# A change to a kernel

A Trainium2 kernel in raw Bass. Each change is traced through the code before it is run; then its result is given, and at the end why.

## The inputs

From the reference program:

~~~python
D_MODEL = 1024
BATCH = 1
SEQ = 512
DEPTH = 2
CHUNK = 64
Q_BLOCK = 128
HEAD_DIM = 64
D_MIX = D_MODEL
A_HEADS = 6
A_LEFT_CHUNKS = 8
A_REL_MAX = 128
A_NUM_REL = CHUNK + A_REL_MAX
B_HEADS = 5
IDX_HEADS = 8
IDX_DIM = 32
TOPK_MAX = 256
C_HEADS = 5
C_Q_RANK = 384
C_KV_RANK = 256
C_NOPE = 64
C_ROPE = 32
C_V = 64
D_FF = 2816
ROPE_THETA = 10000.0
EPS = 1e-6
NEG = -1e30
A_W = A_HEADS * HEAD_DIM
B_W = B_HEADS * HEAD_DIM
C_W = C_HEADS * C_V
IN_SIZES = (A_W, A_W, A_W, B_W, B_W, B_W, IDX_HEADS * IDX_DIM, IDX_DIM, IDX_HEADS,
            C_Q_RANK, C_KV_RANK, C_ROPE)
D_IN = 3 * A_W + 3 * B_W + IDX_HEADS * IDX_DIM + IDX_DIM + IDX_HEADS + C_Q_RANK + C_KV_RANK + C_ROPE
DEPTH_2 = 1
N_MEM = 256
FOX_HEADS = D_MODEL // HEAD_DIM
FOX_W = FOX_HEADS * HEAD_DIM
SB_HEADS = D_MODEL // HEAD_DIM
SB_W = SB_HEADS * HEAD_DIM
LRU_W = D_MODEL
LRU_BLOCKS = D_MODEL // HEAD_DIM
LRU_BW = LRU_W // LRU_BLOCKS
LRU_CONV = 4
LRU_C = 8.0
MEM_HEADS = 4
MEM_W = MEM_HEADS * MEM_HD
def setup_inputs(seed=0):
    out = dict(first_inputs(seed))
    for name, value in second_inputs(seed + 1).items():
        if name != "x":
            out[name + "_2"] = value
    return out
def setup_inputs(seed=0):
    import zlib
    import numpy as np
    out = dict(_drawn_inputs(seed))
    spreads = {}
    factors = {'ffn1_norm': 3.017,
     'mix_norm': 2.918,
     'a_rel_bias': 4.658,
     'c_q_norm': 8.0,
     'c_kv_norm': 8.0,
     'ffn2_norm': 3.848,
     'attn_norm_g_2': 6.161,
     'mem_norm_g_2': 8.0,
     'fox_q_norm_g_2': 8.0,
     'fox_k_norm_g_2': 8.0,
     'lru_conv_b_2': 4.781,
     'lru_b_a_2': 46.94,
     'lru_b_x_2': 40.879,
     'mem_q_norm_g_2': 8.0,
     'mem_k_norm_g_2': 8.0,
     'b_gate_2': 29.943,
     'ffn_norm_g_2': 14.202,
     'ffn_conv_b_2': 40.447}
    for name, (base, spread) in spreads.items():
        noise = np.random.default_rng([zlib.crc32(name.encode()), seed]).standard_normal(out[name].shape)
        drawn = base * np.exp(spread * noise) if base else spread * noise
        out[name] = __import__('jax').numpy.asarray(drawn.astype(out[name].dtype))
    for name, factor in factors.items():
        out[name] = (out[name] * factor).astype(out[name].dtype)
    return out
~~~

## The kernel

This version passes the check below. Parts that the changes do not touch are left out, as marked.

~~~python
from contextlib import ExitStack
import numpy as np
import concourse.bass as bass
from concourse import mybir
F32 = mybir.dt.float32
F32R = mybir.dt.float32r
ACT = mybir.ActivationFunctionType
ALU = mybir.AluOpType
P = 128
S = 512
D = 1024
KT = D // P
TT = S // P
# ... lines 14 to 21 left out
RING = 4
# ... lines 23 to 33 left out
U_FFN = U_GU + U_DN
U_MIX = U_FFN
N_MIX = 25
N_FIRST = 6
U_UQ = U_MIX + N_MIX
U_UKV = U_UQ + 2
U_WOA = U_UKV + 2
# ... lines 41 to 65 left out
def build(nc, A, out):
# ... lines 67 to 84 left out
    RAW = sb("w_raw", [P, RING, D])
# ... lines 86 to 114 left out
    B = [nc.alloc_psum_tensor(f"bank{i}", [P, S], F32) for i in range(8)]
# ... lines 116 to 154 left out
    def slot(c):
        return c % RING
    def raw_tile(c, kt, width):
        return RAW[:, slot(c), 0:kt * width].rearrange("p (k c) -> p k c", k=kt)
    def load(sp, q, c, dst, src):
        sp.wait_ge(w_used, q * RING + (c + 1))
        pass_wait(sp)
        sp.dma_start(dst, src).then_inc(raw_in[slot(c)], 16)
# ... lines 163 to 165 left out
    def hi(act, q, c):
        if isinstance(q, int) and q * RING + c >= UNITS:
            return
        act.wait_ge(raw_in[slot(c)], q * 16 + 16 * (c // RING + 1))
        w = UNIT_WIDTH.get(c, D)
        act.activation(WH[:, slot(c), 0:w], RAW[:, slot(c), 0:w], ACT.Copy).then_inc(w_hi, 1)
# ... lines 172 to 196 left out
    def norm_act_parts(act, src, n, width, dim, t0, n0, ready, stat_bank, dst=None):
# ... lines 198 to 229 left out
    def norm_dve_parts(dve, src, n, width, gain, t0, n0, bc_bank, dst=None):
# ... lines 231 to 253 left out
    def norm_pool(pool, n, t0, dst, width=S):
# ... lines 255 to 263 left out
    def normed(e, n0, k):
        e.wait_ge(nm_lo_odd if k % 2 else nm_lo_even, n0 * (KT // 2) + (k // 2 + 1))
    def h_parts():
        return (lambda k: HH[:, k, :]), (lambda k: HL[:, k, :])
# ... lines 268 to 275 left out
    def down_sp(sp, q, c, wd):
        def rows(qq, cc, k):
            load(sp, qq, cc, RAW[:, slot(cc), :], wd[bass.ds(k, P), :])
# ... lines 279 to 451 left out
    CQH = g("c_q_hi", 42, [P, 3, S], F32R)
    CQL = g("c_q_lo", 48, [P, 3, S], F32R)
    CKH = g("c_kv_hi", 54, [P, 2, S], F32R)
    CKL = g("c_kv_lo", 58, [P, 2, S], F32R)
# ... lines 456 to 488 left out
    pj_ev = sem("projection_read")
    post_mm = sem("post_mm")
    post_done = sem("post_done")
    rope_in = sem("rope_in")
    kr_done = sem("c_rope_key_copied")
# ... lines 494 to 507 left out
    smax_done = sem("scores_masked")
# ... lines 509 to 514 left out
    hv_done = sem("head_values_used")
# ... lines 516 to 518 left out
    y_lo = sem("y_lo")
    def item(unit, kind, dst, M=P, kt=KT, col=0, stride=P, scale=1.0, rows=None, cos=0, units=1, computed=None,
             shared=False, scaled_rows=None):
        computed = computed or (rows.stop if rows else M)
        def columns(w, c, k):
            tile = w[:, slot(c + (k if units == 2 else 0)), :]
            a = k * stride + col
            return tile[:, a:a + computed]
        return dict(unit=unit, kind=kind, dst=dst, M=M, kt=kt, columns=columns, scale=scale, units=units,
                    rows=rows or slice(0, M), cos=cos, computed=computed, shared=shared, scaled_rows=scaled_rows)
# ... lines 529 to 532 left out
    def a_group(g_, unit):
        return [item(unit, "copy", QA[:, g_, :], scale=CHUNK ** -0.5), item(unit + 1, "copy", KA[:, g_, :]),
                item(unit + 2, "v", VA[:, :, g_ * P:(g_ + 1) * P])]
    first_items = (
        [item(0, "rope", IKT[0:32, :], M=32, cos=2, computed=40),
         item(0, "v", VB[:, :, 320:328], M=8, rows=slice(32, 40), shared=True)]
        + [item(1 + t, "rope", IQT[:, t, :], scale=32 ** -0.5, cos=2) for t in range(2)]
        + a_group(0, 3))
    second_items = (
# ... lines 542 to 547 left out
        + [item(16 + t, "v", VB[:, :, t * P:(t + 1) * P]) for t in range(2)]
        + [item(18, "v", VB[:, :, 256:320], M=64, computed=96),
           item(18, "rope_in_place", KC[64:96, 0, :], M=96, rows=slice(64, 96), cos=2, shared=True)])
    c_scale = 96 ** -0.5
    c_items = (
        [item(h // 3, "rope_in_place", QC[0:96, h, :], M=96, kt=3, col=(h % 3) * 96, stride=288 if h < 3 else 192,
              scale=c_scale, rows=slice(64, 96), cos=2) for h in range(5)]
# ... lines 555 to 560 stand in the diff
    def unit_starts(items, s):
        return s == 0 or items[s]["unit"] != items[s - 1]["unit"]
    def unit_ends(items, s):
        return s == len(items) - 1 or items[s]["unit"] != items[s + 1]["unit"]
    def alone(items, s):
        return unit_starts(items, s) and unit_ends(items, s) and items[s]["units"] == 1
    def banked(items, s):
        return sum(1 for t in range(s + 1) if not alone(items, t) and not items[t]["shared"])
    N_M1, N_M2 = banked(first_items, len(first_items) - 1), banked(second_items, len(second_items) - 1)
    N_MM = N_M1 + N_M2 + banked(c_items, len(c_items) - 1)
    class Banks:
        def __init__(self, proj, post, stat=None):
            self.proj, self.post, self.stat_bank = proj, post, stat
        def acc(self, items, s):
            at = s - 1 if items[s]["shared"] else s
            return B[self.proj[at % len(self.proj)]]
        def acc_free(self, items, s):
            last = s - len(self.proj)
            return last + 1 if 0 <= last and last + 1 < s and items[last + 1]["shared"] else last
        def out(self, r):
            return B[self.post[r % len(self.post)]]
        def stat(self, hn, r, n):
# ... lines 583 to 588 stand in the diff
    FIRST = Banks((0, 1, 2, 3), (4, 6))
    def project_pe(*args, **kw):
        for _ in project_pe_parts(*args, **kw):
            pass
    def project_act(*args, **kw):
        for _ in project_act_parts(*args, **kw):
            pass
    def project_dve(*args, **kw):
        for _ in project_dve_parts(*args, **kw):
            pass
    def project_pe_parts(pe, q, c, items, p0, r0, xh, xl, ready=None, width=S, hn0=0, post_ready=None, hook=None,
                         banks=ALONE, thirds=False, third_hook=None):
        r = -1
        todo = {}
        for s in range(len(items) + 2):
            if hook:
                hook(pe, s)
            if s < len(items):
                x = items[s]
                if unit_starts(items, s):
                    split_ready(pe, q, c + x["unit"] + x["units"] - 1)
                if not x["shared"]:
                    pe.wait_ge(pj_ev, p0 + (banks.acc_free(items, s) + 5))
                    for k in range(x["kt"]):
                        if thirds and k in (3, 6):
                            yield
                        if third_hook and k % 3 == 0:
                            third_hook(pe, 3 * s + k // 3)
                        if ready and s == 0:
                            ready(pe, k)
                        last = product3(pe, banks.acc(items, s)[0:x["computed"], 0:width],
                                        x["columns"](WH, c + x["unit"], k), x["columns"](WL, c + x["unit"], k),
                                        xh(k, s), xl(k, s), k == 0, k == x["kt"] - 1)
                    last.then_inc(w_used if alone(items, s) else pj_mm, 1)
# ... lines 623 to 629 stand in the diff
                rr, hn, nc_ = todo[s - 2]
                pe.wait_ge(hn_rr, hn + 1)
                pe.wait_ge(post_done, r0 + (rr + 3 - len(banks.post)))
                for t in range(width // P):
                    src = RR[:, rr % 2, t:t + 1].to_broadcast([P, P]) if nc_ == 1 else TMP[:, t * P:(t + 1) * P]
                    last = pe.transpose(banks.out(rr)[:, t * P:(t + 1) * P], src, c_block(C_ID))
                last.then_inc(post_mm, 1)
            if 1 <= s <= len(items) and items[s - 1]["kind"] not in ("copy", "skip"):
# ... lines 638 to 642 left out
                pe.wait_ge(pj_ev, p0 + (s + 4))
                if x["kind"] == "hnorm":
                    hn = hn0 + x["hn"]
                    todo[s - 1] = (r, hn, x["nc"])
                    stat = banks.stat(x["hn"], r, width // P * x["nc"])
                    if banks.stat_bank is None:
                        pe.wait_ge(post_done, r0 + (r + 3 - len(banks.post)))
# ... lines 650 to 656 left out
                    yield
                    continue
                pe.wait_ge(post_done, r0 + (r + 3 - len(banks.post)))
                pass_wait(pe)
                bank = banks.out(r)
# ... lines 662 to 670 left out
                last.then_inc(post_mm, 1)
            yield
    def project_act_parts(act, q, c, items, p0, r0, width=S, hn0=0, hook=None, m0=0, banks=ALONE, third_hook=None):
        act.drain()
        r = -1
        for s in range(len(items) + (2 if hook else 1)):
# ... lines 677 to 683 stand in the diff
            if s < len(items):
                x = items[s]
                if unit_starts(items, s):
                    hi(act, q, c + x["unit"] + AHEAD)
                M = x["M"]
                src = banks.acc(items, s)[x["rows"] if in_ring(x) else slice(0, M), 0:width]
                if alone(items, s):
                    act.wait_ge(w_used, q * RING + (c + x["unit"] + 5))
                elif not x["shared"]:
                    act.wait_ge(pj_mm, m0 + banked(items, s))
# ... lines 694 to 696 left out
                if in_ring(x):
                    act.wait_ge(post_done, r0 + (r + 1))
                    dst = T[x["rows"], r % 2, 0:width]
                elif dst.shape[0] < M:
                    src = banks.acc(items, s)[x["rows"], 0:width]
                if "free" in x and not in_ring(x):
                    act.wait_ge(*x["free"])
                if "sqb" in x:
                    act.wait_ge(hn_st, hn0 + (x["hn"] + len(x["pair"])))
                    act.activation(dst, src, ACT.Copy, scale=x["scale"])
                    act.activation(SG[:, x["sqb"], 0:width], src, ACT.Square).then_inc(pj_ev, 1)
                else:
                    act.activation(dst, src, ACT.Copy, scale=x["scale"]).then_inc(pj_ev, 1)
                if unit_ends(items, s) and x["units"] == 2:
                    hi(act, q, c + x["unit"] + 1 + AHEAD)
            if 1 <= s <= len(items) and items[s - 1]["kind"] == "hnorm":
                x = items[s - 1]
                n = width // P * x["nc"]
                act.wait_ge(hn_st, hn0 + x["hn"] + 3)
                rr = r_of(items, s - 1)
                act.activation(RS[:, rr % 2, 0:n], banks.stat(x["hn"], rr, n), ACT.Sqrt,
                               bias=EPSC[:, 0:1], scale=1.0 / x["dim"]).then_inc(hn_rt, 1)
            yield
    def r_of(items, s):
        return sum(1 for y in items[:s] if y["kind"] not in ("copy", "skip"))
# ... lines 722 to 730 stand in the diff
                lo(dve, q, c + items[s]["unit"] + AHEAD)
            if s >= 2 and items[s - 2]["kind"] == "hnorm":
                x = items[s - 2]
                r = r_of(items, s - 2)
                dve.wait_ge(post_mm, r0 + (r + 1))
                for dst in x["pair"]:
                    last = dve.scalar_tensor_tensor(dst[0], dst[0], dst[1], banks.out(r)[:, 0:width], ALU.mult,
                                                    ALU.mult)
                last.then_inc(post_done, 1)
            if 1 <= s <= len(items) and items[s - 1]["kind"] not in ("copy", "skip"):
# ... lines 741 to 743 left out
                if x["kind"] == "hnorm":
                    n = width // P * x["nc"]
                    dve.wait_ge(hn_rt, hn0 + x["hn"] + 1)
# ... lines 747 to 752 left out
                    yield
                    continue
                dve.wait_ge(post_mm, r0 + (r + 1))
                bank = banks.out(r)
                if x["kind"] == "v":
                    if "free" in x:
                        dve.wait_ge(*x["free"])
                    dve.tensor_copy(x["dst"], bank[:, 0:width // P * M].rearrange("p (t m) -> p t m", m=M)
                                    ).then_inc(post_done, 1)
                    if s < len(items):
                        second_unit(dve, q, c, items, s)
                    yield
# ... lines 765 to 775 left out
                last.then_inc(post_done, 1)
# ... lines 777 to 779 left out
            yield
    def woven(n_a, n_b, a, b):
        for i in range(n_a):
            for _ in range((i + 1) * n_b // n_a - i * n_b // n_a):
                next(b, None)
            next(a, None)
        for _ in a:
            pass
        for _ in b:
            pass
    def mix_sp(sp, l, q, w_in, w_uq, w_ukv, w_out):
        for t in range(N_MIX):
            load_cols(sp, q, U_MIX + t, w_in, t * P)
        for t, (h, m) in enumerate(((0, 3), (3, 2))):
            load(sp, q, U_UQ + t, raw_tile(U_UQ + t, 3, m * 96),
# ... lines 795 to 805 stand in the diff
    score_steps = [(i, h) for i in range(1, TT) for h in range(8)]
    N_SC = len(score_steps)
    SC_EACH = 3
    def relu_tile(x):
        return CSC[x // 2 % 2][:, :] if x % 2 else SG[:, x // 2 % 2, :]
    def score_pe(pe, x0, x, ready):
        if x == 0:
# ... lines 813 to 841 left out
    def select_rounds(dve):
        for i in range(1, TT):
# ... lines 844 to 847 left out
            for _ in range(P // 8):
# ... lines 849 to 852 left out
                yield
            dve.tensor_scalar(score, score, TAKEN / 1.5, NEG, ALU.is_gt, ALU.mult)
            dve.drain()
    def step(i, width, qk, mask, v, out, group, kts=None):
        return dict(i=i, width=width, qk=qk, mask=mask, v=v, out=out, group=group, kts=width // P)
    def head_steps(q, k, half, mask, group, bank, extra=None):
        steps = []
        for i in range(TT):
            w = (i + 1) * P
            cols = slice(i * P, w)
            steps.append(dict(i=i, width=w, q=(q[0][:, cols], q[1][:, cols]), k=(k[0][:, 0:w], k[1][:, 0:w]),
# ... lines 864 to 868 left out
    def v_halves(tile, at=slice(0, 3, 2)):
# ... lines 870 to 874 left out
    a_steps, a_jobs = [], []
    for g_ in range(3):
        for half in range(2):
            rows = half_rows(half)
            a_steps += head_steps((QH[rows, g_ % 2, :], QAL[rows, g_, :]), (KH[rows, g_ % 2, :], KAL[rows, g_, :]),
                                  half, lambda i, w, half=half: BM[:, half, S - w:S], g_, 3)
        a_jobs += [[(QA[:, g_, :], QH[:, g_ % 2, :], QAL[:, g_, :])], [(KA[:, g_, :], KH[:, g_ % 2, :], KAL[:, g_, :])],
# ... lines 882 to 893 left out
    cb_steps, cb_jobs = [], []
    for n, (h0_, h1_) in enumerate(((1, 2), (3, 4))):
        cb_steps += c_head(h0_, 0, 0, n, 3 + n) + c_head(h1_, 1, 1, n, 3 + n)
        both = slice(h0_, h0_ + 2)
        cb_jobs += [[(QC[0:96, both, :], QH2[n][0:96, :, :], QCL[0:96, both, :])],
# ... lines 899 to 901 left out
    cb_jobs += [[(QC[0:96, 0, :], QH2[0][0:96, 0, :], QCL[0:96, 0, :]), (QB[0:64, 2, :], QH2[0][0:64, 1, :], QBL[0:64, 2, :])],
# ... lines 903 to 905 left out
    for n in range(2):
        slot_ = (3 + n) % 2
        cb_steps += b_head(2 * n, 0, 0, slot_, 6 + n) + b_head(2 * n + 1, 1, 0, slot_, 6 + n)
        cb_jobs += [[(QB[:, n, :], QH2[slot_][:, 0, :], QBL[:, n, :])],
                    [(KB_[:, n, :], KH2[slot_][:, 0, :], KBL[:, n, :])], v_job(VB[:, :, n * P:(n + 1) * P])]
    y_tile_of_group = [0, 1, 2, 6, 7, 5, 3, 4]
    N_STEPS = len(a_steps) + len(cb_steps)
    HEADS, JOBS = N_STEPS // TT, len(a_jobs) + len(cb_jobs)
# ... lines 914 to 918 left out
    class Places:
        def __init__(self, scores, turned, n_turned, probs, parts=None, late=False):
# ... lines 921 to 923 left out
            self.rounds = self.used - TT + 2
        def block(self, part, x):
            tile = self.parts[part]
            at = x["i"] * P
            return tile[:, at:at + (x["i"] + 1) * KEY_STRIDE].rearrange("p (k c) -> p k c", c=KEY_STRIDE)[:, :, 0:P]
        def keys(self, part, kt):
            return self.parts[part][:, kt * KEY_STRIDE + kt * P:kt * KEY_STRIDE + S]
    WITH_PROJECTIONS = Places(lambda n, w: B[n % 2][:, 0:w], lambda m, a, b: B[2 + 2 * (m % 2)][:, a:b], 2,
                              lambda m, w: (GU[:, 0, 0:w], GU[:, 1, 0:w], PROB2[:, 0:w], PROB3[:, 0:w])[m % 4], PT_X)
    IN_CB = Places(lambda n, w: B[n % 2][:, 0:w], lambda m, a, b: B[(2, 3, 6)[m % 3]][:, a:b], 3,
                   lambda m, w: (SG[:, 0, 0:w], SG[:, 1, 0:w], TMP[:, 0:w], T[:, 0, 0:w])[m % 4], PT_CB)
    def split_act(act, jobs, j, s0, waits=()):
        for w in waits:
            act.wait_ge(*w)
        for raw, hi_, lo_ in jobs[j]:
            last = act.activation(hi_, raw, ACT.Copy)
        last.then_inc(sp_hi, 1)
# ... lines 941 to 960 left out
    def attend_pe_parts(pe, steps, n0, l0, h0, s0, y0, at, hook=None, banks=2):
        for n in range(len(steps) + at.rounds):
            if n < len(steps):
                x = steps[n]
                if hook:
                    hook(pe, n)
                if n % 8 == 0:
                    pe.wait_ge(sp_lo, s0 + (3 * (n // 8) + 2))
                pe.wait_ge(smax_done, n0 + (n + 1))
# ... lines 970 to 976 left out
            if n >= at.used and (n - at.used) % TT == 0 and n - at.used < len(steps):
                h = (n - at.used) // TT
                x = steps[h * TT]
                if h % 2 == 0:
                    pe.wait_ge(sp_lo, s0 + (3 * (h // 2) + 3))
                    pe.wait_ge(y_lo, y0 + (h // 2 + 3 - banks))
# ... lines 983 to 991 left out
                last.then_inc(hv_done, 1)
# ... lines 993 to 1000 left out
            yield
    def attend_act_parts(act, steps, n0, h0, s0, y_of, jobs, waits, at, hook=None):
        act.drain()
        pairs = len(jobs) // 3
        for n in range(len(steps) + at.rounds):
            if hook:
                hook(act, n)
            if n < len(steps):
                w = steps[n]["width"]
                act.wait_ge(smax_done, n0 + (n + 3))
# ... lines 1011 to 1013 left out
            for m in turned_at(n - at.copied, len(steps), at.late):
                w = steps[m]["width"]
                act.wait_ge(tr_done, n0 + (m + 3))
                if m % TT == 0:
                    act.wait_ge(hv_done, h0 + (m // TT + 1))
# ... lines 1019 to 1021 left out
            if pair is not None:
                act.wait_ge(hv_done, h0 + (2 * pair + 3))
                for bank, dst_hi, dst_lo in y_of(steps[8 * pair]["group"]):
                    act.activation(dst_hi, B[bank][:, :], ACT.Copy).then_inc(y_hi, 1)
            if n < len(steps):
                pair = n // 8
                if n % 8 == 5:
                    if pair > 0:
                        split_act(act, jobs, 3 * pair + 2, s0, waits(3 * pair + 2) + [(hv_done, h0 + (2 * pair + 1))])
                    if pair + 1 < pairs:
                        used = [(qk_done, n0 + 8 * (pair - 1) + 8)] if pair else []
                        split_act(act, jobs, 3 * (pair + 1), s0, waits(3 * (pair + 1)) + used)
                if n % 8 == 6 and pair + 1 < pairs:
                    split_act(act, jobs, 3 * (pair + 1) + 1, s0, waits(3 * (pair + 1) + 1))
            yield
    def attend_dve_parts(dve, steps, n0, y0, y_of, at, hook=None):
        dve.drain()
        for n in range(len(steps) + at.rounds):
# ... lines 1040 to 1044 left out
            if n < len(steps):
                x = steps[n]
                if hook:
                    hook(dve, n)
# ... lines 1049 to 1052 left out
                dve.tensor_tensor_reduce(out=at.probs(n, w), in0=at.scores(n, w), in1=x["mask"],
                                         scale=-1.0, scalar=3.0e38, op0=ALU.add, op1=ALU.min,
                                         accum_out=MX[:, n % 4:n % 4 + 1]).then_inc(smax_done, 1)
# ... lines 1056 to 1069 left out
            if pair is not None:
                for bank, dst_hi, dst_lo in y_of(steps[8 * pair]["group"]):
                    dve.wait_ge(y_hi, y0 + (pair + 1))
                    dve.tensor_tensor(dst_lo, B[bank][:, :], dst_hi.bitcast(F32), ALU.subtract).then_inc(y_lo, 1)
            yield
# ... lines 1075 to 1079 left out
    def mem_pe_parts(pe, steps, n0, y0, at, bank_free):
        for n in range(len(steps) + LAG + 1):
            if n < len(steps):
                x = steps[n]
                pe.wait_ge(smax_done, n0 + (n + 1))
# ... lines 1085 to 1095 left out
            if n > LAG:
# ... lines 1097 to 1099 left out
                for a, (bank, rows, vc) in enumerate(x["out"]):
                    if group_starts(steps, m):
                        pe.wait_ge(y_lo, y0 + bank_free(x["group"], a))
# ... lines 1103 to 1107 left out
            yield
    def mem_act_parts(act, steps, n0, y_of, at):
        act.drain()
        for n in range(len(steps) + LAG + 3):
            if n < len(steps):
                w = steps[n]["width"]
                act.wait_ge(smax_done, n0 + (n + 3))
# ... lines 1115 to 1128 left out
            yield
    def mem_dve_parts(dve, steps, n0, y0, y_of, per_group, at):
        dve.drain()
        for n in range(len(steps) + LAG + 3):
            if n < len(steps):
# ... lines 1134 to 1138 left out
                dve.tensor_tensor_reduce(out=at.probs(n, w), in0=at.scores(n, w), in1=x["mask"],
                                         scale=-1.0, scalar=3.0e38, op0=ALU.add, op1=ALU.min,
                                         accum_out=MX[:, n % 4:n % 4 + 1]).then_inc(smax_done, 1)
# ... lines 1142 to 1150 left out
            if group is not None:
                for a, (bank, dst_hi, dst_lo) in enumerate(y_of(group)):
                    dve.wait_ge(y_hi, y0 + (per_group * group + a + 1))
                    dve.tensor_tensor(dst_lo, B[bank][:, :], dst_hi.bitcast(F32), ALU.subtract).then_inc(y_lo, 1)
            yield
# ... lines 1156 to 1165 left out
    def bias_dma(pool, l, h):
        if h >= 2:
            pool.wait_ge(smax_done, l * N_STEPS + (TT * (h - 1) + 2))
# ... lines 1169 to 1176 left out
    def a_output_pe(pe, l, q, m):
        if m == 0:
            split_ready(pe, q, U_WOA + 2)
            pe.wait_ge(y_lo, l * 8 + (3 + 2))
        pe.wait_ge(wa_done, l * KT + (m + 1))
        for k in range(3):
            yh, yl = y_tile(k)
            last = products(pe, B[(5, 7)[m % 2]][:, :], U_WOA + k, slice(m * P, (m + 1) * P), yh, yl, k == 0, k == 2)
# ... lines 1185 to 1214 left out
    N_T, N_N = 8 + 3 + 2, 3
    XL = 3 * KT
    N_A = len(a_steps)
# ... lines 1218 to 1221 left out
    cq_parts = (lambda k: CQH[:, k, :]), (lambda k: CQL[:, k, :])
    ckv_parts = (lambda k: CKH[:, k, :]), (lambda k: CKL[:, k, :])
    NORMS_ACT = {10: (0,), 12: (0,), 14: (0, 1), 16: (1,), 18: (1,)}
    NORMS_PE = NORMS_DVE = {11: (0,), 13: (0,), 15: (1,), 17: (1,)}
    A_SPLITS = {7: (0, 1), 8: (2,)}
    C_SPLITS = {8: 0, 12: 1, 15: 2}
    def a_job_waits(l):
        def waits(j):
            g_, part = divmod(j, 3)
            if part < 2:
# ... lines 1232 to 1242 stand in the diff
        for n in at.get(s, ()):
            next(norms[n], None)
    dram_x = nc.dram_tensor("parked_x", (P, KT * S), F32, kind="Internal").ap()
    x_flat = X[:, :, :].rearrange("p k s -> p (k s)")
    def matrix(l, n):
        return A[n][bass.ds(l, 1)].rearrange("a r c -> (a r) c")
    def layer_sp(sp, l):
        q = l * QL
        ffn_sp(sp, q, 0, matrix(l, "ffn1_w_gate"), matrix(l, "ffn1_w_up"), matrix(l, "ffn1_w_down"))
        mix_sp(sp, l, q, matrix(l, "w_mix"), matrix(l, "c_w_uq"), matrix(l, "c_w_ukv"), matrix(l, "w_out"))
        ffn_sp(sp, q + 0, U_FFN2, matrix(l, "ffn2_w_gate"), matrix(l, "ffn2_w_up"), matrix(l, "ffn2_w_down"))
    def layer_act(act, l):
# ... lines 1255 to 1257 left out
        norm_act(act, x_tile, KT, S, D, l * N_T, l * N_N,
                 lambda e, k: e.wait_ge(x_done, l * XL + (KT + k + 1)), B[0], h_parts())
# ... lines 1260 to 1263 left out
        norms = (norm_act_parts(act, cq_tile, 3, S, 384, l * N_T + 8, l * N_N + 1, relu_used, B[7], cq_parts),
                 norm_act_parts(act, ckv_tile, 2, S, 256, l * N_T + 11, l * N_N + 2, no_wait, B[7], ckv_parts))
        def first_hook(e, s):
            if s in A_SPLITS:
                e.drain()
                for j in A_SPLITS[s]:
                    split_act(e, a_jobs, j, l * JOBS, [(post_done, l * N_POSTS + (N_P1 + 2))] if j == 2 else [])
        project_act(act, q, U_MIX, first_items, l * N_ITEMS, l * N_POSTS, m0=l * N_MM, hook=first_hook, banks=FIRST)
        def second_hook(e, s):
# ... lines 1273 to 1294 stand in the diff
                hi(e, q, U_WO + OUT_SPLITS[n])
        attend_act(act, cb_steps, l * N_STEPS + N_A, l * HEADS + 6, l * JOBS + len(a_jobs), layer_y, cb_jobs,
                   lambda j: [(post_done, l * N_POSTS + (N_POSTS + 2)), (k4_in, l * 16 + 16)], IN_CB, hook=out_hook)
        for m in range(KT):
            hi(act, q, U_WO + m + AHEAD)
        gained_act(act, l * 2 + 1, lambda k: vl_at(l, V_FFN2 + k),
                   lambda e, k: e.wait_ge(x_done, l * XL + (2 * KT + k + 1)))
        ffn_act(act, q, U_FFN2, l * 2 + 1)
    def layer_dve(dve, l):
# ... lines 1304 to 1308 left out
        norm_dve(dve, x_tile, KT, S, lambda k: VC[:, V_MIX + k:V_MIX + k + 1], l * N_T, l * N_N, B[1], h_parts())
        dve.wait_ge(rope_in, l * 16 + 16)
        pass_wait(dve)
        rounds = select_rounds(dve)
        norms = (norm_dve_parts(dve, cq_tile, 3, S, lambda k: VC[:, V_CQ + k:V_CQ + k + 1], l * N_T + 8,
                                l * N_N + 1, B[7], cq_parts),
                 norm_dve_parts(dve, ckv_tile, 2, S, lambda k: VC[:, V_CKV + k:V_CKV + k + 1], l * N_T + 11,
                                l * N_N + 2, B[7], ckv_parts))
        project_dve(dve, q, U_MIX, first_items, l * N_ITEMS, l * N_POSTS, banks=FIRST)
        bias_dve(dve, l, 0)
        def hook(e, n):
            if n % TT == 3 and n // TT + 1 < 6:
                bias_dve(e, l, n // TT + 1)
            next_round(rounds, 1 if n >= 4 else 0)
# ... lines 1323 to 1336 stand in the diff
                lo(e, q, U_WO + OUT_SPLITS[n])
            next_round(rounds, 1 if n < B_FROM - 1 else N_ROUNDS if n == B_FROM - 1 else 0)
            if n % TT == 3 and n // TT < KT:
                a_output_dve(e, l, n // TT)
        attend_dve(dve, cb_steps, l * N_STEPS + N_A, l * 8 + 3, layer_y, IN_CB, hook=out_hook)
        out_dve(dve, q, U_WO)
# ... lines 1343 to 1346 left out
    def layer_pool(pool, l):
# ... lines 1348 to 1353 left out
        norm_pool(pool, KT, l * N_T, h_parts())
# ... lines 1355 to 1357 left out
        pool.wait_ge(post_done, l * N_POSTS + 3)
# ... lines 1359 to 1361 left out
        for j in range(3):
            split_pool(pool, a_jobs, j, l * JOBS)
        bias_dma(pool, l, 2)
        split_pool(pool, a_jobs, 3, l * JOBS)
        split_pool(pool, a_jobs, 4, l * JOBS)
        bias_dma(pool, l, 3)
        bias_dma(pool, l, 4)
        for j in range(5, 8):
            split_pool(pool, a_jobs, j, l * JOBS)
        bias_dma(pool, l, 5)
        norm_pool(pool, 3, l * N_T + 8, cq_parts)
        norm_pool(pool, 2, l * N_T + 11, ckv_parts)
        split_pool(pool, a_jobs, 8, l * JOBS)
        pool.wait_ge(post_done, l * N_POSTS + (N_P1 + 7 + 2))
        pass_wait(pool)
        pool.dma_start(KB_[0:64, 2, :], QB[64:128, 2, :]).then_inc(k4_in, 16)
        pool.wait_ge(post_done, l * N_POSTS + (N_P2 + 2))
        pool.wait_ge(smax_done, l * N_STEPS + (N_A + 2))
        pass_wait(pool)
        pool.drain()
        for h in range(1, 5):
            pool.tensor_copy(KC[64:96, h, :], KC[64:96, 0, :]).then_inc(kr_done, 1)
        pool.drain()
        for j in range(len(cb_jobs)):
            split_pool(pool, cb_jobs, j, l * JOBS + len(a_jobs))
        ffn_pool(pool, l * 2 + 1)
    def layer_pe(pe, l):
        q = l * QL
        hh, hl = h_parts()
        ffn_pe(pe, q, 0, l * 2)
        norm_pe(pe, KT, S, l * N_T, l * N_N, B[0], B[1])
        def index_ready(e):
            e.wait_ge(ik_in, l * 48 + 48)
            e.wait_ge(post_done, l * N_POSTS + (4 + 2))
        norms = (norm_pe_parts(pe, 3, S, l * N_T + 8, l * N_N + 1, B[7], B[7]),
                 norm_pe_parts(pe, 2, S, l * N_T + 11, l * N_N + 2, B[7], B[7]))
        project_pe(pe, q, U_MIX, first_items, l * N_ITEMS, l * N_POSTS,
                   lambda k, s: hh(k), lambda k, s: hl(k),
                   ready=lambda e, k: normed(e, l * N_N, k), banks=FIRST)
        def first_scores(e, n):
            if n == 0:
                e.wait_ge(pj_ev, l * N_ITEMS + (N_I1 + 4))
                e.wait_ge(post_done, l * N_POSTS + (N_P1 + 2))
        def second_hook(e, s):
# ... lines 1406 to 1425 stand in the diff
                a_output_pe(e, l, q, n // TT)
        attend_pe(pe, cb_steps, l * N_STEPS + N_A, l * N_STEPS + N_A, l * HEADS + 6, l * JOBS + len(a_jobs), l * 8 + 3,
                  IN_CB, hook=out_hook, banks=1)
        out_pe(pe, q, U_WO, l * XL + 2 * KT, lambda e, k: e.wait_ge(y_lo, l * 8 + (8 + 2)),
               [y_tile(k) for k in range(3, 8)])
        ffn_pe(pe, q, U_FFN2, l * 2 + 1)
# ... lines 1432 to 1517 left out
    P0, R0 = LAYERS * N_ITEMS, LAYERS * N_POSTS
# ... lines 1519 to 1539 left out
    def acc_parts(n):
        return mem_parts if n == OF_MEM else h_parts()
# ... lines 1542 to 1553 left out
    def acc_add(pool, n):
        acc = acc_sum_tile(n)
        if n:
            pool.wait_ge(as_stat, n)
        for k in range(1, KT):
            pool.wait_ge(as_sq, KT * n + k + 1)
            pool.tensor_tensor(acc, acc_square_tile(n, 0) if k == 1 else acc, acc_square_tile(n, k), ALU.add
# ... lines 1561 to 1581 left out
        before = KT // 2 if n == OF_H else 0
# ... lines 1583 to 1636 left out
    def pair_items(unit0, tile, gain, hn0):
        out_ = []
        for h in range(4):
            pair = [(tile(2 * h), v2(gain)), (tile(2 * h + 1), v2(gain + 1))]
            for t in range(2):
                x = item(unit0 + 2 * h + t, "hnorm" if t else "skip", tile(2 * h + t))
                x.update(sqb=t, sq=[0, 1], nc=1, hn=hn0 + h, dim=256, pair=pair)
# ... lines 1644 to 1649 left out
    def fox_pair_items(pair, unit, hn, free=None):
        out_ = []
        for a, (tile, gain) in enumerate(((FXQ, W_FQ), (FXK, W_FK))):
            dst = pair_slot(tile, pair)
            x = item(unit + a, "hnorm", dst)
            x.update(sqb=(hn + a) % 2, sq=[(hn + a) % 2], nc=2, hn=hn + a, dim=64, pair=[(dst, v2(gain))])
            out_.append(x)
        out_.append(item(unit + 2, "v", value_slot(pair)))
# ... lines 1658 to 1666 left out
    def sb_pair_items(pair, unit, free):
        out_ = [item(unit, "copy", pair_slot(FXQ, pair), scale=0.125), item(unit + 1, "copy", pair_slot(FXK, pair)),
                item(unit + 2, "v", value_slot(pair))]
# ... lines 1670 to 1702 left out
    SM, SF = LAYERS * N_STEPS, LAYERS * N_STEPS + 16
    YM, YF, YS = 16, 24, 32
    MEM_STEPS_AND_TAIL, FOX_STEPS_AND_TAIL = 16 + LAG + 3, 64 + WITH_PROJECTIONS.rounds
    HF, JF = LAYERS * HEADS, LAYERS * JOBS
# ... lines 1707 to 1799 left out
    def branch_pe(pe, c, b, ready, bank_read):
        hh, hl = h_parts()
# ... lines 1802 to 1831 left out
    def sb_span(tile, kt, frm=None):
# ... lines 1833 to 1835 left out
    def sb_pe(pe, first):
        for n in range(len(sb_seq) + 6):
            if n < len(sb_seq):
# ... lines 1839 to 1842 left out
                if n % 8 == 0:
                    p = n // 8
                    pe.wait_ge(post_done, RS1 + (p - 1 if p >= 2 else 0) + 2)
# ... lines 1846 to 1864 left out
            if n >= 3 and (n - 3) % 4 == 3 and (n - 3) < len(sb_seq):
                h = (n - 3) // 4
                pe.wait_ge(wt_done, 4 * h + 8)
                if h % 2 == 0:
                    pe.wait_ge(y_lo, YS + (h // 2 - 1 + 2))
# ... lines 1870 to 1878 left out
    def sb_act(act):
# ... lines 1880 to 1885 left out
        for n in range(len(sb_seq) + 9):
# ... lines 1887 to 1906 left out
            if n % 8 in (5, 6) and 2 <= pair < 8:
                a = n % 8 - 5
                act.wait_ge(pj_ev, PS1 + (3 * (pair - 2) + a + 1) + 4)
# ... lines 1910 to 1917 left out
    def sb_dve(dve):
        dve.drain()
        for n in range(len(sb_seq) + 9):
# ... lines 1921 to 1933 left out
            if group is not None:
                for bank, dst_hi, dst_lo in pair_y(group):
                    dve.wait_ge(y_hi, YS + (group + 1))
                    dve.tensor_tensor(dst_lo, B[bank][:, :], dst_hi.bitcast(F32), ALU.subtract).then_inc(y_lo, 1)
# ... lines 1938 to 2087 left out
    def lru_pe(pe, c):
        hh, hl = h_parts()
# ... lines 2090 to 2176 left out
    def up2_pe(pe, c, f):
        hh, hl = h_parts()
# ... lines 2179 to 2233 left out
    def block2_act(act):
# ... lines 2235 to 2252 left out
        act.wait_ge(hv_done, HF + 1)
# ... lines 2254 to 2356 left out
    def block2_pe(pe):
        hh, hl = h_parts()
# ... lines 2359 to 2374 left out
        project_pe(pe, 0, C0 + U_MEMQ, memq_items, PQ, RQ, *h_of, hn0=HQ, post_ready=lambda e: e.wait_ge(ff_y, 1))
        pe.wait_ge(post_done, RF + 2)
# ... lines 2377 to 2379 left out
        branch_pe(pe, C0 + U_BR["mem"], 0, lambda e: e.wait_ge(y_lo, YF + 2),
# ... lines 2381 to 2388 left out
        branch_pe(pe, C0 + U_BR["fox"], 1, lambda e: e.wait_ge(y_lo, YS + 2),
                  lambda e: e.wait_ge(pl_done, SPT + 64 + 2))
        woven(SB_WOVEN, 3 * (len(sb_items1) + 2), sb_pe(pe, lambda e: e.wait_ge(mx_done, 2 * KT + 2)),
              project_pe_parts(pe, 0, C0 + U_SB, sb_items1, PS1, RS1, *h_of, banks=WOVEN_SB, thirds=True))
        stored_branch_pe(pe, C0 + U_BR["sb"], 2, lambda e: e.wait_ge(y_lo, YS + 8 + 2),
# ... lines 2394 to 2397 left out
        out_pe(pe, 0, C0 + U_OUT2, X0, lambda e, k: e.wait_ge(ml_done, k + 2), [(hh(k), hl(k)) for k in range(KT)])
# ... lines 2399 to 2538 left out
~~~

## The check

Each version is built for the chip and then run in the instruction-level simulator with its race detector on. The run must end, and the outputs must be finite and agree with the reference within bounds. A version can fail by a data race, a semaphore race, a deadlock, NaN or inf, wrong values, a read of memory that it has not written, or a refusal by the build. The simulator fills memory that was never written with NaN and refuses most reads of bytes that still belong to an earlier tile. The race detector takes semaphore waits and drains, with what follows from them, as order. Queue order serves between TensorE's matmuls and transposes, except in the row-tile case below; on another engine it does not order a compute instruction's write after an earlier compute instruction's read, whatever the distance. It also counts as data races, when nothing orders them, two engines on one PSUM bank and 32-partition quadrant, reads included; two matmuls from different row tiles of one tiling mode into one bank and quadrant; and two Pool instructions in which different Q7 cores both read or both write the same 16 partitions, the cores being counted from each operand's start partition. A wait on an engine's compute instruction covers its earlier compute instructions. Most reads of SBUF or PSUM bytes last written under another tensor's name are refused, padding included.

## Change 1, to the kernel above

~~~diff
--- before.py
+++ after.py
@@ -555,6 +555,9 @@
         + [item(2, "copy", KC[0:64, h, :], M=64, kt=2, col=h * P, stride=0, units=2) for h in range(5)]
         + [item(2, "v", VCV[:, :, h * 64:(h + 1) * 64], M=64, kt=2, col=h * P + 64, stride=0, units=2)
            for h in range(5)])
+    N_OWN = len(second_items)
+    woven_items = second_items + [dict(x, unit=x["unit"] + N_MIX - N_FIRST) for x in c_items]
+    N_PARTS = 3 * N_OWN + len(c_items) + 2
     N_I1, N_I2 = len(first_items), len(first_items) + len(second_items)
     N_P1, N_P2 = len(posts(first_items)), len(posts(first_items)) + len(posts(second_items))
     N_ITEMS, N_POSTS = N_I2 + len(c_items), N_P2 + len(posts(c_items))
@@ -583,6 +586,12 @@
             if self.stat_bank is None:
                 return self.out(r)[:, 0:n]
             return B[self.stat_bank][:, (hn % 2) * 64:(hn % 2) * 64 + n]
+    class WithC(Banks):
+        def acc(self, items, s):
+            at = s - 1 if items[s]["shared"] else s
+            return B[5] if at < N_OWN else B[(5, 7)[(at - N_OWN) % 2]]
+        def acc_free(self, items, s):
+            return super().acc_free(items, s) if s < N_OWN + 2 else s - 2
     ALONE = Banks((0, 1, 2, 3), (4, 5), 6)
     WOVEN = Banks((5,), (6, 7))
     WOVEN_SB = Banks((5,), (6,))
@@ -623,7 +632,7 @@
                     if not alone(items, s) and (unit_ends(items, s) or items[s + 1]["shared"]):
                         pe.drain()
                         pe.sem_inc(w_used, x["units"])
-            if thirds and (s >= len(items) or items[s]["shared"]):
+            if thirds and (items[-1]["kt"] == KT if s >= len(items) else items[s]["shared"]):
                 yield
                 yield
             if s - 2 >= 0 and s - 2 < len(items) and items[s - 2]["kind"] == "hnorm":
@@ -677,7 +686,7 @@
             if third_hook:
                 for t in range(3):
                     third_hook(act, 3 * s + t)
-                    if t < 2:
+                    if t < 2 and (items[min(s, len(items) - 1)]["kt"] == KT):
                         yield
             if hook:
                 hook(act, s)
@@ -722,9 +731,12 @@
     def second_unit(dve, q, c, items, s):
         if unit_ends(items, s) and items[s]["units"] == 2:
             lo(dve, q, c + items[s]["unit"] + 1 + AHEAD)
-    def project_dve_parts(dve, q, c, items, p0, r0, width=S, hn0=0, hook=None, banks=ALONE):
+    def project_dve_parts(dve, q, c, items, p0, r0, width=S, hn0=0, hook=None, banks=ALONE, thirds=False):
         dve.drain()
         for s in range(len(items) + 2):
+            if thirds and items[min(s, len(items) - 1)]["kt"] == KT:
+                yield
+                yield
             if hook:
                 hook(dve, s - 1)
             if s < len(items) and unit_starts(items, s):
@@ -795,11 +807,11 @@
                  w_uq[:, h * 96:(h + m) * 96].rearrange("(k p) c -> p k c", p=P))
         for k in range(2):
             load(sp, q, U_UKV + k, RAW[:, slot(U_UKV + k), 0:640], w_ukv[k * P:(k + 1) * P, :])
+        for k in range(3):
+            load(sp, q, U_WOA + k, RAW[:, slot(U_WOA + k), :], w_out[k * P:(k + 1) * P, :])
         sp.wait_ge(hv_done, l * HEADS + 7)
         pass_wait(sp)
         sp.dma_start(x_flat, dram_x).then_inc(x_back, 16)
-        for k in range(3):
-            load(sp, q, U_WOA + k, RAW[:, slot(U_WOA + k), :], w_out[k * P:(k + 1) * P, :])
         for m in range(KT):
             load(sp, q, U_WO + m, raw_tile(U_WO + m, 5, P),
                  w_out[3 * P:8 * P, m * P:(m + 1) * P].rearrange("(k p) c -> p k c", p=P))
@@ -1232,11 +1244,11 @@
                 return [(pj_ev, l * N_ITEMS + (N_I1 + 3 * (g_ - 1) + part + 1 + 4))]
             return [(post_done, l * N_POSTS + (N_P1 + g_ + 2))]
         return waits
-    IN_FIRST = Banks((5,), (6,))
+    IN_FIRST = WithC((5,), (6,))
     def next_round(rounds, n):
         for _ in range(n):
             next(rounds, None)
-    A_ROUNDS = len(a_steps) + 2
+    A_ROUNDS = len(a_steps) + 5
     B_FROM, N_ROUNDS = 5 * TT, (TT - 1) * (P // 8) + 1
     OUT_SPLITS = {16: 0, 38: 1}
     def next_parts(norms, at, s):
@@ -1273,22 +1285,23 @@
             if s in (10, 14):
                 e.drain()
             next_parts(norms, NORMS_ACT, s)
+            if s == N_OWN + 5:
+                e.wait_ge(smax_done, l * N_STEPS + (N_A + 2))
+            if s - N_OWN in C_SPLITS:
+                e.drain()
+                j = C_SPLITS[s - N_OWN]
+                e.wait_ge(kr_done, l * 4 + 4)
+                split_act(e, cb_jobs, j, l * JOBS + len(a_jobs),
+                          [(post_done, l * N_POSTS + (N_P2 + (3, 3, 8)[j] + 2))]
+                          + ([(hv_done, l * HEADS + 6 + 1)] if j == 2 else []))
         act.wait_ge(x_parked, l * 16 + 16)
         pass_wait(act)
-        woven(A_ROUNDS, 3 * (len(second_items) + 2),
+        woven(A_ROUNDS, N_PARTS,
               attend_act_parts(act, a_steps, l * N_STEPS, l * HEADS, l * JOBS, layer_y, a_jobs, a_job_waits(l),
                                WITH_PROJECTIONS),
-              project_act_parts(act, q, U_MIX + N_FIRST, second_items, l * N_ITEMS + N_I1, l * N_POSTS + N_P1,
+              project_act_parts(act, q, U_MIX + N_FIRST, woven_items, l * N_ITEMS + N_I1, l * N_POSTS + N_P1,
                                 m0=l * N_MM + N_M1, hook=second_hook, banks=IN_FIRST,
                                 third_hook=lambda e, x: score_act(e, l * N_SC, x)))
-        def c_hook(e, s):
-            if s in C_SPLITS:
-                e.drain()
-                j = C_SPLITS[s]
-                e.wait_ge(kr_done, l * 4 + 4)
-                split_act(e, cb_jobs, j, l * JOBS + len(a_jobs), [(post_done, l * N_POSTS + (N_P2 + (3, 3, 8)[j] + 2))])
-        project_act(act, q, U_UQ, c_items, l * N_ITEMS + N_I2, l * N_POSTS + N_P2, m0=l * N_MM + N_M1 + N_M2,
-                    hook=c_hook)
         hi(act, q, U_WOA + 2)
         def out_hook(e, n):
             if n in OUT_SPLITS:
@@ -1323,14 +1336,13 @@
         def second_hook(e, s):
             score_dve(e, l * N_SC, s + 1)
             next_parts(norms, NORMS_DVE, s)
+            next_round(rounds, 1 if s >= N_OWN else 0)
         dve.wait_ge(x_parked, l * 16 + 16)
         pass_wait(dve)
-        woven(A_ROUNDS, len(second_items) + 2,
+        woven(A_ROUNDS, N_PARTS,
               attend_dve_parts(dve, a_steps, l * N_STEPS, l * 8, layer_y, WITH_PROJECTIONS, hook=hook),
-              project_dve_parts(dve, q, U_MIX + N_FIRST, second_items, l * N_ITEMS + N_I1, l * N_POSTS + N_P1,
-                                hook=second_hook, banks=IN_FIRST))
-        project_dve(dve, q, U_UQ, c_items, l * N_ITEMS + N_I2, l * N_POSTS + N_P2,
-                    hook=lambda e, s: next_round(rounds, 1))
+              project_dve_parts(dve, q, U_MIX + N_FIRST, woven_items, l * N_ITEMS + N_I1, l * N_POSTS + N_P1,
+                                hook=second_hook, banks=IN_FIRST, thirds=True))
         lo(dve, q, U_WOA + 2)
         def out_hook(e, n):
             if n in OUT_SPLITS:
@@ -1406,20 +1418,18 @@
             if s == 15:
                 e.wait_ge(nm_hf, l * N_T + 11)
             next_parts(norms, NORMS_PE, s)
-        woven(A_ROUNDS, 3 * (len(second_items) + 2),
+            if s == N_OWN:
+                for k in range(2):
+                    normed(e, l * N_N + 2, k)
+        def x_part(part):
+            return lambda k, s: (h_parts() if s < N_OWN else cq_parts if s < N_OWN + 5 else ckv_parts)[part](k)
+        woven(A_ROUNDS, N_PARTS,
               attend_pe_parts(pe, a_steps, l * N_STEPS, l * N_STEPS, l * HEADS, l * JOBS, l * 8, WITH_PROJECTIONS,
                               hook=first_scores, banks=1),
-              project_pe_parts(pe, q, U_MIX + N_FIRST, second_items, l * N_ITEMS + N_I1, l * N_POSTS + N_P1,
-                               lambda k, s: hh(k), lambda k, s: hl(k), hook=second_hook, banks=IN_FIRST, thirds=True,
+              project_pe_parts(pe, q, U_MIX + N_FIRST, woven_items, l * N_ITEMS + N_I1, l * N_POSTS + N_P1,
+                               x_part(0), x_part(1), hook=second_hook, banks=IN_FIRST, thirds=True,
                                third_hook=lambda e, x: score_pe(e, l * N_SC, x, index_ready)))
-        pe.wait_ge(pj_ev, l * N_ITEMS + (N_I2 + 4))
-        pe.wait_ge(post_done, l * N_POSTS + (N_P2 + 2))
-        pe.wait_ge(y_lo, l * 8 + (3 + 2))
-        for k in range(2):
-            normed(pe, l * N_N + 2, k)
-        project_pe(pe, q, U_UQ, c_items, l * N_ITEMS + N_I2, l * N_POSTS + N_P2,
-                   lambda k, s: (cq_parts if s < 5 else ckv_parts)[0](k),
-                   lambda k, s: (cq_parts if s < 5 else ckv_parts)[1](k))
+        pe.wait_ge(pj_ev, l * N_ITEMS + (N_ITEMS + 4))
         pe.wait_ge(post_done, l * N_POSTS + (N_POSTS + 2))
         def out_hook(e, n):
             if n % TT == 2 and n // TT < KT:
~~~

### Trace

1. Hunks in order.
 - `N_OWN`, `woven_items`, `N_PARTS`: the C items follow the second items, with `unit` shifted by `N_MIX - N_FIRST` = 19.
 - `WithC`: C accumulators use B5 and B7; `acc_free` changes from `N_OWN + 2`.
 - PE, ACT and DVE projections: the third-yields now depend on `kt`.
 - `mix_sp`: WOA loads move ahead of the `hv_done` wait and the `x_back` DMA.
 - `IN_FIRST` becomes `WithC`; `A_ROUNDS` goes from 24+2 to 24+5.
 - ACT: C splits move into `second_hook`, with new `smax_done` and `hv_done` waits.
 - DVE: one weave; selection rounds are called from `second_hook`.
 - PE: one weave; `normed` moves to `s == N_OWN`; the waits on `pj_ev` N_I2+4, `post_done` N_P2+2 and `y_lo` 3+2 go, and a `pj_ev` N_ITEMS+4 wait comes in.

2. Counts. Nineteen second units, with unit 18 holding a shared item, suggest `N_OWN` = 20, though some lines are left out. `c_items` has 5+5+5 = 15. So `N_PARTS` = 60+15+2 = 77, and `A_ROUNDS` = 29 since `a_steps` has 3·2·4 = 24.
 - PE yields three times per own item (k = 3, 6 and the end; the shared item by its explicit pair) and once per C item, as kt is 3 or 2. The tail adds 2, giving 77.
 - ACT loops 37 times: 60+17 = 77. DVE does the same. The three generators stay in step.

3. Do units and counters line up? `c_items` unit 0 becomes 19, and `U_MIX + 6 + 19` = `U_MIX + 25` = `U_UQ`; unit 2 becomes `U_UKV`. `banked(woven_items, 20+j)` is `N_M2 + banked(c_items, j)`, and `m0` stayed `l * N_MM + N_M1`, so the `pj_mm` values match. `p0`, `r0` continue through N_I2 and N_P2. Consistent.

4. Accumulator banks. s=20 uses B5 and takes `super()`: last = 19, so the wait is p0+24, which with the base of 4 means items 0..19 are evicted. s=21 uses B7 and waits for item 20. s=22 uses B5 with s-2 = 20, waiting p0+25: items 0..20 evicted, and item 20 was the last in B5. s=34 uses B5 and waits for item 32. Each reuse is covered.

5. B7 also serves the two norms. Could the first C write at s=21 meet a DVE or ACT read of it? `second_hook` on PE at s=20 runs `normed(e, l * N_N + 2, k)` for k = 0 and 1, DVE's and Pool's outputs of the second norm, which follow the DVE gains that read B7; the cq norm precedes it on both engines. ACT's statistic reads lie upstream of those gains. B7 is free of the norms by then.

6. Attention banks: A uses B0, B1, B2, B4 and output B3; projections use B5, B6, B7. Disjoint. The Trainium skill makes any two engines on one bank and quadrant at once a collision, so this disjointness is what lets the removed `y_lo` wait go during C. Is that wait also needed later, where `IN_CB` turns into B3? DVE issues A's last `y_lo` subtraction before any cb `smax_done`; cb probabilities need that smax, ACT needs the probabilities, and the transposes follow. `a_output_pe` at n=2 also waits `y_lo` 3+2. The read of B3 is ordered.

7. Post ring. PE waits `post_done` r0+(r+2) with the single bank B6, so all earlier posts are done. ACT waits r0+(r+1) before writing `T[:, r % 2]`, so post r-2 is done. The removed N_P2+2 wait is subsumed.

8. Deadlock through the new ACT wait at s=25? It is part 65; 25·77//29 = 66, so it runs in weave round 24, after ACT attend rounds 0..23. It needs smax of step 23, from DVE attend round 23, which follows DVE parts 0..62. PE attend round 23 follows the same 63 parts. Part 62 is s=22: it needs ACT evictions through item 21, ACT part 61. No arrow leads back to part 65. DVE's `lo` for the first WOA unit, which needs ACT's `hi` at s=25, is itself part 65, after attend 23.

9. PE at part 60 blocks on `normed`. Pool must first pass `bias_dma(pool, l, 5)`: smax 4·4+2 = 18, i.e. step 15. PE reaches part 60 in round 22 with scores through 21 issued. Splits 5 to 7 come from ACT rounds 13 and 14. Pool gets through.

10. ACT at s=28 (part 68, round 25) waits `kr_done`. Pool needs job 8, whose ACT half is at round 21, all second posts, and smax 24+2. All lie earlier.

11. ACT at s=35 (part 75, round 28) waits `hv_done` +6+1, the last A head. PE performs that at round `20 + at.used`; `at.used` is left out, but `rounds = used - 2` and 24+5 suggest 7, hence round 27. PE parts before it end at 73, needing ACT only to 72. Turned copies of step 23 must have issued by ACT round 27; `at.copied` is unseen, and a lag up to 4 fits. No cycle appears.

12. Weights. `hi` for WOA unit 0 falls at s=25 if `AHEAD` is 2. Were its load still behind `hv_done` 7, ACT would stall the weave; the moved loop avoids that. WOA 0 needs slot reuse after `U_UQ` (item 22), WOA 1 after item 24, WOA 2 after item 34, and `hi(U_WOA + 2)` follows the weave. `x_back` now comes after WOA 2's load, and nothing before item 34 needs it.

13. Moved writes. KC rows go at s=25 and after, behind smax of all A steps, the same condition Pool uses before `KC[64:96, h, :]`. V splits follow `hv_done`. QC writes at s=20..24 follow item 20's `pj_mm`, so `h_parts()` was consumed through item 19. Does QC or VCV share bytes with live A buffers? The placing lines are left out; nothing printed shows an overlap.

14. Removed drains at the start of the C projection on ACT and DVE: ACT's evictions wait on `pj_mm`, whose matmuls waited on earlier `pj_ev`; DVE posts wait on `post_mm`, which waited on `post_done`. Both chains order a later write after the engine's older reads.

15. Selection rounds. DVE calls `hook(dve, s - 1)`, so s-1 from 20 to 35 gives 16 rounds instead of 17. Attend adds 20; `out_hook` adds 19 and then up to 49 at n=19. Nothing is lost. Score hooks get larger x (ACT already saw 65 against 24 steps), so an unseen guard evidently exists.

16. Weighing: the banks, counters, weave order and weight ring all close. The riskiest access is the first B7 matmul at s=21, closed by `normed(e, l * N_N + 2, k)`. The residual doubt is hidden aliasing of QC and VCV, which could show as a data race or as a refused read. The forecast is a pass.

Verdict before the run: it passes the check (chance of passing: 70 in 100).

### Result

The version passed the check. It also gave the right result on a Trainium2 chip.

## Why change 1 passed

A near version deadlocked:

~~~text
DeadlockException: Deadlock detected!
simulate(): machine quiescent with 49 timeline(s) still parked — deadlock:
  core 0 I-11465: parked on SemWait { wait: SyncWait { sync_type: semaphore, id: 174, ant_name: Some("pair_hi"), wait_mode: sem_ge_imm, wait_value: Some(10), wait_reg: None }, receive_overhead_ns: 35 }
  core 0 I-13795: parked on SemWait { wait: SyncWait { sync_type: semaphore, id: 146, ant_name: Some("projection_read"), wait_mode: sem_ge_imm, wait_value: Some(37), wait_reg: None }, receive_overhead_ns: 29 }
[cut]
~~~

From that version to this one:

~~~diff
--- before.py
+++ after.py
@@ -808,9 +808,9 @@
         for k in range(2):
             load(sp, q, U_UKV + k, RAW[:, slot(U_UKV + k), 0:640], w_ukv[k * P:(k + 1) * P, :])
+        for k in range(3):
+            load(sp, q, U_WOA + k, RAW[:, slot(U_WOA + k), :], w_out[k * P:(k + 1) * P, :])
         sp.wait_ge(hv_done, l * HEADS + 7)
         pass_wait(sp)
         sp.dma_start(x_flat, dram_x).then_inc(x_back, 16)
-        for k in range(3):
-            load(sp, q, U_WOA + k, RAW[:, slot(U_WOA + k), :], w_out[k * P:(k + 1) * P, :])
         for m in range(KT):
             load(sp, q, U_WO + m, raw_tile(U_WO + m, 5, P),
@@ -1286,4 +1286,6 @@
                 e.drain()
             next_parts(norms, NORMS_ACT, s)
+            if s == N_OWN + 5:
+                e.wait_ge(smax_done, l * N_STEPS + (N_A + 2))
             if s - N_OWN in C_SPLITS:
                 e.drain()
@@ -1291,5 +1293,6 @@
                 e.wait_ge(kr_done, l * 4 + 4)
                 split_act(e, cb_jobs, j, l * JOBS + len(a_jobs),
-                          [(post_done, l * N_POSTS + (N_P2 + (3, 3, 8)[j] + 2)), (hv_done, l * HEADS + 6 + 1)])
+                          [(post_done, l * N_POSTS + (N_P2 + (3, 3, 8)[j] + 2))]
+                          + ([(hv_done, l * HEADS + 6 + 1)] if j == 2 else []))
         act.wait_ge(x_parked, l * 16 + 16)
         pass_wait(act)
~~~

It could most easily have broken in the weave: PE and ACT each run attention and projection in one program order, so no projection part may wait for an attention round that comes later in the weave when something ahead of that round needs that part or what stands behind it.

Near version: the `U_WOA` loads stood behind `sp.wait_ge(hv_done, l * HEADS + 7)`, all six A heads. ACT calls `hi(act, q, c + x["unit"] + AHEAD)` at s=25, which with `AHEAD` 2 (not printed) waits for the first such load, so item 25 is never evicted. The message fits. `projection_read` 37 = 7 + 26 + 4 asks for item 25, PE's `acc_free` at s=27. That is part 67, round 25, while the last head's `hv_done` comes at round 27 if `at.used` is 7 (not printed; step 11 infers it). `pair_hi` 10, one more than nine A jobs, is likely Pool waiting for the first C split. Which engine owns each id is likely, not stated.

Moving the loads above the wait breaks the cycle. At s=28 an `hv_done` wait would close it again (not run), so only `j == 2` keeps one, at s=35. The s=25 `smax_done` wait likely replaces the order that the late loads gave. The kernel before the change ran C after the whole weave.

The trace in hindsight. The forecast was right. Step 12 decided it: "Were its load still behind `hv_done` 7, ACT would stall the weave; the moved loop avoids that" is the near version's deadlock, and step 11 closes the remaining `hv_done` wait at s=35. Recounted: 77 parts, 29 rounds, s=25 is part 65 in round 24, s=35 is part 75 in round 28; all hold. Step 16 named B7 as the riskiest access, while the failed neighbour points to steps 11 and 12.

The message's 37 supports the guessed `N_OWN` of 20. Guesses on left-out lines were `N_OWN` in step 2, `at.used` and `at.copied` in 11, `AHEAD` and the readers of `x_back` in 12, aliasing in 13 and the score guard in 15. The pass settles these doubts for the simulator; the chip run gave the right result.

To carry over. When a phase is woven into an earlier one, follow every wait of its parts, loads on the DMA queue included, and check that none needs a round of the earlier phase placed later in the same engines' program order.
